# Rescheduling of the start and end of a four-layer hybrid kernel: input loads, adaLN modulation blocks, interleaved norm work, and the fused last down-projection, final norm and stores

A Trainium2 kernel in raw Bass for eight cores, reviewed for correctness before it was run.

## The reference

~~~python
import jax, jax.numpy as jnp
from jax import lax
import numpy as np
D_MODEL = 1024
BATCH = 8
SEQ = 2048
DEPTH = 4
N_MIXERS = 2
CONV_WIDTH = 3
ML_HEADS = 4
ML_V_DIM = D_MODEL // ML_HEADS
ML_QK_DIM = ML_V_DIM // 2
ML_QK_W = ML_HEADS * ML_QK_DIM
ML_V_W = ML_HEADS * ML_V_DIM
ML_IN_W = 2 * ML_QK_W + 2 * ML_V_W + 2 * ML_HEADS
ML_CHUNK = 64
GATE_SOFTCAP = 15.0
D_FF = ((8 * D_MODEL // 3 + 127) // 128) * 128
EPS = 1e-6
kernel_name = "hybrid_shortconv_mlstm_convffn_adaln"
def rms_norm(x, g):
    xf = x.astype(jnp.float32)
    y = xf * lax.rsqrt(jnp.mean(xf * xf, axis=-1, keepdims=True) + EPS)
    return (y * g.astype(jnp.float32)).astype(x.dtype)
def modulate(h, shift, scale):
    return h * (1 + scale[:, None, :]) + shift[:, None, :]
def causal_dwconv(x, w):
    k_w = w.shape[0]
    s = x.shape[1]
    xp = jnp.pad(x, ((0, 0), (k_w - 1, 0), (0, 0)))
    y = w[0] * xp[:, 0:s]
    for j in range(1, k_w):
        y = y + w[j] * xp[:, j:j + s]
    return y
def softcap(t):
    return GATE_SOFTCAP * jnp.tanh(t / GATE_SOFTCAP)
def short_conv_mixer(h, w_in, conv_w, w_out):
    bcu = h @ w_in
    gb, gc, u = jnp.split(bcu, 3, axis=-1)
    y = gb * causal_dwconv(gc * u, conv_w)
    return y @ w_out
def mlstm_chunkwise(q, k, v, ig, logf):
    bsz, nh, s, dk = q.shape
    dv = v.shape[-1]
    nc = s // ML_CHUNK
    def to_chunks(t):
        t = t.reshape((bsz, nh, nc, ML_CHUNK) + t.shape[3:])
        return jnp.moveaxis(t, 2, 0)
    causal = jnp.tril(jnp.ones((ML_CHUNK, ML_CHUNK), dtype=bool))
    def step(carry, inp):
        c_st, n_st, m_st = carry
        qc, kc, vc, ic, fc = inp
        b = jnp.cumsum(fc, axis=-1)
        d_log = b[..., :, None] - b[..., None, :] + ic[..., None, :]
        d_log = jnp.where(causal, d_log, -jnp.inf)
        inter = b + m_st[..., None]
        m_t = jnp.maximum(inter, jnp.max(d_log, axis=-1))
        p = jnp.exp(d_log - m_t[..., None])
        sc = jnp.einsum('bhtd,bhsd->bhts', qc, kc) * p
        a = jnp.exp(inter - m_t)
        num = a[..., None] * jnp.einsum('bhvd,bhtd->bhtv', c_st, qc) + jnp.einsum('bhts,bhsv->bhtv', sc, vc)
        den = a * jnp.einsum('bhd,bhtd->bht', n_st, qc) + jnp.sum(sc, axis=-1)
        hc = num / jnp.maximum(jnp.abs(den), jnp.exp(-m_t))[..., None]
        b_last = b[..., -1]
        w_log = b_last[..., None] - b + ic
        m_new = jnp.maximum(b_last + m_st, jnp.max(w_log, axis=-1))
        decay = jnp.exp(b_last + m_st - m_new)
        w = jnp.exp(w_log - m_new[..., None])
        c_new = decay[..., None, None] * c_st + jnp.einsum('bhs,bhsv,bhsd->bhvd', w, vc, kc)
        n_new = decay[..., None] * n_st + jnp.einsum('bhs,bhsd->bhd', w, kc)
        return (c_new, n_new, m_new), hc
    init = (jnp.zeros((bsz, nh, dv, dk), jnp.float32),
            jnp.zeros((bsz, nh, dk), jnp.float32),
            jnp.zeros((bsz, nh), jnp.float32))
    _, hs = lax.scan(step, init, (to_chunks(q), to_chunks(k), to_chunks(v), to_chunks(ig), to_chunks(logf)))
    return jnp.moveaxis(hs, 0, 2).reshape(bsz, nh, s, dv)
def mlstm_mixer(h, w_in, b_i, b_f, norm_g, w_out):
    bsz, s, _ = h.shape
    proj = h @ w_in
    q, k, v, o, ig, fg = jnp.split(
        proj, [ML_QK_W, 2 * ML_QK_W, 2 * ML_QK_W + ML_V_W, 2 * ML_QK_W + 2 * ML_V_W,
               2 * ML_QK_W + 2 * ML_V_W + ML_HEADS], axis=-1)
    def heads(t, d):
        return t.reshape(bsz, s, ML_HEADS, d).transpose(0, 2, 1, 3).astype(jnp.float32)
    qh = heads(q, ML_QK_DIM) * (ML_QK_DIM ** -0.5)
    kh = heads(k, ML_QK_DIM)
    vh = heads(v, ML_V_DIM)
    i_pre = softcap((ig + b_i).astype(jnp.float32)).transpose(0, 2, 1)
    logf = jax.nn.log_sigmoid(softcap((fg + b_f).astype(jnp.float32))).transpose(0, 2, 1)
    hh = mlstm_chunkwise(qh, kh, vh, i_pre, logf)
    hh = hh * lax.rsqrt(jnp.mean(hh * hh, axis=-1, keepdims=True) + EPS)
    hh = hh.transpose(0, 2, 1, 3).reshape(bsz, s, ML_V_W) * norm_g.astype(jnp.float32)
    y = (hh * jax.nn.sigmoid(o.astype(jnp.float32))).astype(h.dtype)
    return y @ w_out
def conv_ffn(h, w_up, conv_w, conv_b, w_down):
    u = causal_dwconv(h @ w_up, conv_w) + conv_b
    g, val = jnp.split(u, 2, axis=-1)
    return (jax.nn.silu(g) * val) @ w_down
def setup_inputs(seed: int = 0) -> dict:
    key = jax.random.key(seed)
    ks = jax.random.split(key, 24)
    n_sc = (DEPTH + 1) // 2
    n_ml = DEPTH // 2
    d = D_MODEL
    f32 = jnp.float32
    nrm = lambda k, shape, s: jax.random.normal(k, shape, f32) * s
    return {
        "x": nrm(ks[0], (BATCH, SEQ, d), 1.0),
        "c": nrm(ks[1], (BATCH, d), 1.0),
        "ada_w": nrm(ks[2], (DEPTH, d, 6 * d), 0.2 * d ** -0.5),
        "ada_b": nrm(ks[3], (DEPTH, 6 * d), 0.02),
        "norm_mix_g": 1.0 + nrm(ks[4], (DEPTH, d), 0.05),
        "norm_ffn_g": 1.0 + nrm(ks[5], (DEPTH, d), 0.05),
        "sc_w_in": nrm(ks[6], (n_sc, d, 3 * d), d ** -0.5),
        "sc_conv_w": nrm(ks[7], (n_sc, CONV_WIDTH, d), CONV_WIDTH ** -0.5),
        "sc_w_out": nrm(ks[8], (n_sc, d, d), d ** -0.5),
        "ml_w_in": nrm(ks[9], (n_ml, d, ML_IN_W), d ** -0.5),
        "ml_b_i": nrm(ks[10], (n_ml, ML_HEADS), 0.1),
        "ml_b_f": jnp.linspace(3.0, 6.0, ML_HEADS, dtype=f32)[None, :] + nrm(ks[11], (n_ml, ML_HEADS), 0.1),
        "ml_norm_g": 1.0 + nrm(ks[12], (n_ml, ML_V_W), 0.05),
        "ml_w_out": nrm(ks[13], (n_ml, ML_V_W, d), ML_V_W ** -0.5),
        "ffn_w_up": nrm(ks[14], (DEPTH, d, 2 * D_FF), d ** -0.5),
        "ffn_conv_w": nrm(ks[15], (DEPTH, CONV_WIDTH, 2 * D_FF), CONV_WIDTH ** -0.5),
        "ffn_conv_b": nrm(ks[16], (DEPTH, 2 * D_FF), 0.02),
        "ffn_w_down": nrm(ks[17], (DEPTH, D_FF, d), D_FF ** -0.5),
        "final_norm_g": 1.0 + nrm(ks[18], (d,), 0.05),
    }
def reference(x, c, ada_w, ada_b, norm_mix_g, norm_ffn_g, sc_w_in, sc_conv_w, sc_w_out,
              ml_w_in, ml_b_i, ml_b_f, ml_norm_g, ml_w_out, ffn_w_up, ffn_conv_w, ffn_conv_b,
              ffn_w_down, final_norm_g):
    cond = jax.nn.silu(c)
    for layer in range(DEPTH):
        mod = cond @ ada_w[layer] + ada_b[layer]
        sh1, sc1, g1, sh2, sc2, g2 = jnp.split(mod, 6, axis=-1)
        h = modulate(rms_norm(x, norm_mix_g[layer]), sh1, sc1)
        j = layer // N_MIXERS
        if layer % N_MIXERS == 0:
            y = short_conv_mixer(h, sc_w_in[j], sc_conv_w[j], sc_w_out[j])
        else:
            y = mlstm_mixer(h, ml_w_in[j], ml_b_i[j], ml_b_f[j], ml_norm_g[j], ml_w_out[j])
        x = x + (1 + g1)[:, None, :] * y
        h = modulate(rms_norm(x, norm_ffn_g[layer]), sh2, sc2)
        x = x + (1 + g2)[:, None, :] * conv_ffn(h, ffn_w_up[layer], ffn_conv_w[layer], ffn_conv_b[layer], ffn_w_down[layer])
    return rms_norm(x, final_norm_g)
~~~

## The kernel before

This version passed the check below.

Parts that the change does not touch are left out, as marked.

~~~python
import numpy as np
from contextlib import ExitStack
import concourse.bass as bass
import concourse.mybir as mybir
from concourse.bass_utils import run_bass_kernel_spmd
F32 = mybir.dt.float32
BF16 = mybir.dt.bfloat16
AF = mybir.ActivationFunctionType
ALU = mybir.AluOpType
DT_SIZE = {F32: 4, BF16: 2}
D = 1024
T = 2048
DEPTH = 4
DFF = 2816
NUP = 2 * DFF // 128
NCH = 8
HALF = 1024
TT = 512
NS = 4
EPS = 1e-6
HEADS = 4
DV = 256
DK = 128
W_BYTES = 71680
ML_IN = 3080
PL = 320
P_ADAB, P_NMG, P_NFG, P_MIX, P_FCW, P_FCB = 0, 48, 56, 64, 136, 268
P_C = DEPTH * PL
P_FNG = P_C + 8
NP_COLS = P_FNG + 8
# ... lines 31 to 64 left out
class Sched:
    ENGS = ("pe", "dve", "act", "pool", "sp")
    def __init__(self, nc, es):
        self.nc = nc
        self.es = es
        self.semobj = {e: es.enter_context(nc.semaphore("s_" + e)) for e in self.ENGS}
# ... lines 71 to 76 left out
    def dma_sem(self, name):
        self.semobj[name] = self.es.enter_context(self.nc.semaphore(name))
        self.dmacnt[name] = 0
        return name
    def _access(self, name, lo, hi, write, tok, deps):
        ivs = self.mem.get(name)
        if ivs is None:
# ... lines 84 to 118 left out
        self.mem[name] = merged
    def op(self, eng, fn, reads=(), writes=(), mark=True, dma=None, extra_deps=()):
        if dma is not None:
            self.dmacnt[dma] += 16
# ... lines 123 to 149 left out
        for k, v in deps.items():
# ... lines 151 to 158 left out
            self.seen[eng][k] = v
            waits.append((k, v))
        self.ops[eng].append((waits, fn, tok if (mark or dma is not None) else None))
        self.nops += 1
        return tok
    def wait_only(self, eng, toks):
        waits = []
        for k, v in toks:
            if self.seen[eng].get(k, 0) < v:
                self.seen[eng][k] = v
                waits.append((k, v))
        self.ops[eng].append((waits, None, None))
    def act(self, out, in_, func, **kw):
        reads = [in_] + [v for k, v in kw.items() if _isap(v) and k != "accum_out"]
        writes = [out] + ([kw["accum_out"]] if "accum_out" in kw else [])
        return self.op("act", lambda e: e.activation(out=out, in_=in_, func=func, **kw), reads, writes)
    def tt(self, out, in0, in1, op):
        return self.op("dve", lambda e: e.tensor_tensor(out=out, in0=in0, in1=in1, op=op), [in0, in1], [out])
    def tt_pool(self, out, in0, in1, op):
        return self.op("pool", lambda e: e.tensor_tensor(out=out, in0=in0, in1=in1, op=op), [in0, in1], [out])
    def copy_pool(self, out, in_):
# ... lines 180 to 184 left out
    def ts(self, out, in0, s1, s2, op0, op1=None):
# ... lines 186 to 188 left out
        return self.op("dve", lambda e: e.tensor_scalar(out=out, in0=in0, scalar1=s1, scalar2=s2, op0=op0, op1=op1), reads, [out])
    def copy(self, out, in_):
        return self.op("dve", lambda e: e.tensor_copy(out=out, in_=in_), [in_], [out])
    def ts_pool(self, out, in0, s1, s2, op0, op1):
# ... lines 193 to 199 left out
    def recip(self, out, in_):
        return self.op("dve", lambda e: e.reciprocal(out=out, in_=in_), [in_], [out])
    def mm(self, out, lhsT, rhs, start, stop, mark):
        return self.op("pe", lambda e: e.matmul(out, lhsT=lhsT, rhs=rhs, start=start, stop=stop),
                       [lhsT, rhs], [out], mark=mark)
    def group(self, out, lhs_list, rhs_list):
        n = len(lhs_list)
        for k in range(n):
            self.mm(out, lhs_list[k], rhs_list[k], k == 0, k == n - 1, k == n - 1)
    def transpose(self, out, in_, ident):
        return self.op("pe", lambda e: e.transpose(out, in_, ident), [in_, ident], [out])
    def dma(self, eng, out, in_, sem, writes=None, after=()):
        w = writes if writes is not None else ([] if _is_dram(out) else [out])
        r = [] if _is_dram(in_) else [in_]
# ... lines 214 to 235 left out
def build_program(layer_ids, final_norm=True):
# ... lines 237 to 241 left out
    dr["xT"] = nc.dram_tensor("xT", [D, T], F32, kind="ExternalInput").ap()
    dr["params"] = nc.dram_tensor("params", [128, NP_COLS], F32, kind="ExternalInput").ap()
    dr["consts"] = nc.dram_tensor("consts", [128, 512], F32, kind="ExternalInput").ap()
    dr["ada_w"] = nc.dram_tensor("ada_w", [nl, D, 6 * D], F32, kind="ExternalInput").ap()
    dr["ffn_w_up"] = nc.dram_tensor("ffn_w_up", [nl, D, 2 * DFF], F32, kind="ExternalInput").ap()
    dr["ffn_w_down"] = nc.dram_tensor("ffn_w_down", [nl, DFF, D], F32, kind="ExternalInput").ap()
    if sc_layers:
        dr["sc_w_in"] = nc.dram_tensor("sc_w_in", [len(sc_layers), D, 3 * D], F32, kind="ExternalInput").ap()
        dr["sc_w_out"] = nc.dram_tensor("sc_w_out", [len(sc_layers), D, D], F32, kind="ExternalInput").ap()
    if ml_layers:
        dr["ml_w_in"] = nc.dram_tensor("ml_w_in", [len(ml_layers), D, ML_IN], F32, kind="ExternalInput").ap()
        dr["ml_w_out"] = nc.dram_tensor("ml_w_out", [len(ml_layers), D, D], F32, kind="ExternalInput").ap()
    yT = nc.dram_tensor("yT", [D, T], F32, kind="ExternalOutput").ap()
    with ExitStack() as es:
        S = Sched(nc, es)
        def sb(name, shape, dt):
            return es.enter_context(nc.sbuf_tensor(name, shape, dt))
# ... lines 259 to 273 left out
        ps = es.enter_context(nc.psum_tensor("ps", [128, 8, 512], F32))
# ... lines 275 to 317 left out
        VS = cv_([3, HEADS, DV], BF16)
        KT = cv_([2, HEADS, 128], BF16)
        AT = cv_([2, HEADS, 128], BF16)
        JUNK = cv_([HEADS, DV], BF16)
        so_v = cv_([8, HALF], BF16)
        th_o = cv_([2, 512], F32)
        G1 = cv_([64], F32)
        TH = cv_([8, 8], F32)
# ... lines 326 to 329 left out
        EX = cv_([3, 8, 4], F32)
        exb = cv_([8, 4], BF16)
        DN = cv_([2, 4], F32)
        RR = cv_([2, 4], F32)
        SSQ = cv_([2, 4], F32)
        FV = cv_([2, 4], F32)
        C32 = cv_([HEADS, DV], F32)
        Cbf = cv_([HEADS, DV], BF16)
        n32 = cv_([HEADS], F32)
        nbf = cv_([HEADS], BF16)
        assert cv_.off <= norm_off
        ring_sem = [S.dma_sem("ring%d" % i) for i in range(NS)]
        ring2_sem = [S.dma_sem("ringb%d" % i) for i in range(NS)]
        ld_sem = [S.dma_sem("ld%d" % i) for i in range(2 * NCH)]
        misc_sem = S.dma_sem("ldmisc")
        misc2_sem = S.dma_sem("ldmisc2")
        cst_sem = [S.dma_sem("cst%d" % i) for i in range(3)]
        st_sem = S.dma_sem("st")
        S.dma("sp", params[:, :], dr["params"], misc_sem)
        S.dma("sp", consts[:, 0:128], dr["consts"][:, 128:256], misc2_sem)
        S.dma("sp", consts[:, 128:256], dr["consts"][:, 384:512], cst_sem[0])
        S.dma("pool", ident_bf[:, :], dr["consts"][:, 0:128], cst_sem[1])
        S.dma("pool", ones_bf[:, :], dr["consts"][:, 384:512], cst_sem[2])
        xTv = dr["xT"].rearrange("(c p) t -> p c t", p=128)
        for hf in range(2):
            for c in range(NCH):
                hs = slice(hf * HALF, (hf + 1) * HALF)
                S.dma("sp", x_sb[:, c, hs], xTv[:, c, hs], ld_sem[2 * c + hf],
                      after=[(ring_sem[3], 16)] if hf else ())
        for h in range(HEADS):
            S.copy(tri4[:, h, :], tri_f)
        S.act(condT[:, :], params[:, P_C:P_C + 8], AF.Silu)
        blocks = []
        state = {"issued": 0, "consumed": 0}
        def issue_next():
            i = state["issued"]
            src, kc, ncols = blocks[i]
            s = i % NS
            if isinstance(src, tuple):
                for n, part in enumerate(src):
                    cs = slice(n * ncols, (n + 1) * ncols)
                    S.dma("pool", ring[:, s, 0:kc, cs], part, (ring_sem, ring2_sem)[n][s], writes=[ring[:, s, :, cs]])
            else:
                S.dma("pool", ring[:, s, 0:kc, 0:ncols], src, ring_sem[s], writes=[ring[:, s, :, :]])
            state["issued"] += 1
        def wblock(w_ap, r0, nrows, c0, ncols):
            src = w_ap[r0:r0 + nrows, c0:c0 + ncols].rearrange("(kc p) n -> p kc n", p=128)
            blocks.append((src, nrows // 128, ncols))
            return len(blocks) - 1
        def wblock_two(w_ap, c0s, n):
            src = tuple(w_ap[0:D, c0:c0 + n].rearrange("(kc p) n -> p kc n", p=128) for c0 in c0s)
            blocks.append((src, D // 128, n))
            return len(blocks) - 1
        def use_block(bi, hold=0):
            assert bi == state["consumed"], (bi, state["consumed"])
            while state["issued"] < min(len(blocks), bi + NS - hold):
# ... lines 386 to 391 left out
        BANKS = (0, 1, 2, 3, 5, 6, 7)
        PAIRS = (0, 2, 6)
# ... lines 394 to 398 left out
        def next_pair():
# ... lines 400 to 402 left out
            return b
        def next_bank():
            b = min(BANKS, key=lambda p: bank_use[p])
            touch(b)
            return ps[:, b, :]
        def pcol(col):
            return params[:, col:col + 1]
        def wchunks(slot, m, nk=NCH):
            return [slot[:, k, m * 128:(m + 1) * 128] for k in range(nk)]
        def hcols(hf, sl):
            return [h_sb[:, hf, k, sl] for k in range(NCH)]
        def ada_parts(li):
            l = layer_ids[li]
            slot_l = l % 2
# ... lines 417 to 420 left out
            def consume(j, bi):
                slot = use_block(bi)
                for m in range(4):
                    q = 4 * j + m
                    S.group(psa[:, q:q + 1], wchunks(slot, m), [condT[:, k:k + 1] for k in range(NCH)])
                done_block(bi)
            def finalize(lo, hi):
                md = mods[:, slot_l, lo:hi]
                S.tt(md, psa[:, lo:hi], params[:, pb + P_ADAB + lo:pb + P_ADAB + hi], ALU.add)
                for (o_sc, o_g, pg) in ((8, 16, P_NMG), (32, 40, P_NFG)):
                    a_sc = mods[:, slot_l, o_sc:o_sc + 8]
                    a_g = mods[:, slot_l, o_g:o_g + 8]
                    if lo <= o_sc < hi:
                        S.stt(a_sc, a_sc, 1.0, params[:, pb + pg:pb + pg + 8], ALU.add, ALU.mult)
                    if lo <= o_g < hi:
                        S.ts(a_g, a_g, 1.0, None, ALU.add)
            return reg, consume, finalize
        ada0 = ada_parts(0)
        def ada_head():
            bis = [ada0[0](j) for j in range(4)]
            def run():
                for j, bi in enumerate(bis):
                    ada0[1](j, bi)
                ada0[2](0, 16)
            return run
        def rstd_from(pn, rsv):
            S.act(rsv, pn, AF.Ln, scale=1.0 / D, bias=eps_col)
            S.act(rsv, rsv, AF.Exp, scale=-0.5)
        def apply_step(hf, t2, c, gm_ap, sh_ap, on_pool=False):
            tok = slice(hf * HALF + t2 * TT, hf * HALF + (t2 + 1) * TT)
            tn = tmpn_v[:, c % 2, :]
            S.stt(tn, x_sb[:, c, tok], gm_ap[:, c:c + 1], rs_v[:, t2, :], ALU.mult, ALU.mult)
            dst = h_sb[:, hf, c, t2 * TT:(t2 + 1) * TT]
            if on_pool:
                S.ts_pool(dst, tn, sh_ap[:, c:c + 1], 1.0, ALU.add, ALU.mult)
            else:
                S.act(dst, tn, AF.Identity, bias=sh_ap[:, c:c + 1], scale=1.0)
        def norm_direct(hf, t2, dst):
            tok = slice(hf * HALF + t2 * TT, hf * HALF + (t2 + 1) * TT)
            for c in range(NCH):
                S.act(dst(c), x_sb[:, c, tok], AF.Square)
            pn = next_bank()
            S.group(pn, [ones_bf[:, :]] * NCH, [dst(c) for c in range(NCH)])
            rstd_from(pn, rs_v[:, t2, :])
        def norm_first(hf, gm_ap, sh_ap):
            def run():
                for t2 in range(2):
                    norm_direct(hf, t2, lambda c: h_sb[:, hf, c, t2 * TT:(t2 + 1) * TT])
                    for c in range(NCH):
                        apply_step(hf, t2, c, gm_ap, sh_ap)
            return run
        def final_step(hf, t2, c):
            tok = slice(hf * HALF + t2 * TT, hf * HALF + (t2 + 1) * TT)
            xs = x_sb[:, c, tok]
            S.stt(xs, xs, params[:, P_FNG + c:P_FNG + c + 1], rs_v[:, t2, :], ALU.mult, ALU.mult)
        class Side:
            def __init__(self, hf, gm_ap=None, sh_ap=None, dve_sum=False, pool_add=False):
                self.a, self.b = [], []
                self.dve_sum = dve_sum
                for t2 in range(2):
                    for c in range(NCH):
                        self.a.append(lambda t2=t2, c=c: self.square(hf, t2, c))
                for t2 in range(2):
                    self.b.append(lambda t2=t2: self.total(t2))
                    self.b.append(lambda t2=t2: rstd_from(self.pn, rs_v[:, t2, :]))
                for t2 in range(2):
                    for c in range(NCH):
                        if gm_ap is None:
                            self.b.append(lambda t2=t2, c=c: final_step(hf, t2, c))
                        else:
                            self.b.append(lambda t2=t2, c=c: apply_step(hf, t2, c, gm_ap, sh_ap, pool_add))
            def square(self, hf, t2, c):
                tok = slice(hf * HALF + t2 * TT, hf * HALF + (t2 + 1) * TT)
                if c == 0:
                    S.act(acc_v, x_sb[:, c, tok], AF.Square)
                else:
                    S.act(tmpn_v[:, c % 2, :], x_sb[:, c, tok], AF.Square)
# ... lines 498 to 502 left out
            def tick_a(self):
                if self.a:
                    self.a.pop(0)()
            def tick_b(self):
                if self.a:
                    self.a.pop(0)()
                elif self.b:
                    self.b.pop(0)()
            def rest(self):
                while self.a or self.b:
                    self.tick_b()
        def xupdate(pb_ap, mc, hf, t2, gate_ap):
            tok = slice(hf * HALF + t2 * TT, hf * HALF + (t2 + 1) * TT)
            xs = x_sb[:, mc, tok]
            S.stt(xs, pb_ap, gate_ap[:, mc:mc + 1], xs, ALU.mult, ALU.add)
        def conv3(dst, src, w_cols):
            w0, w1, w2 = w_cols
            n = HALF
            S.ts(dst, src[:, 2:2 + n], w2, None, ALU.mult)
            S.stt(dst, src[:, 1:1 + n], w1, dst, ALU.mult, ALU.add)
            S.stt(dst, src[:, 0:n], w0, dst, ALU.mult, ALU.add)
        def halo_in(dst2, halo_ap, hf):
            if hf == 0:
                S.memset(dst2, 0.0)
            else:
                S.copy(dst2, halo_ap)
        def outproj(wo, hf, md, side, rhs_fn, hooks=()):
            gate = md[:, 16:24]
            slots = [use_block(bi, hold=i) for i, bi in enumerate(wo)]
            for t2 in range(2):
                for cg in range(2):
                    for m in range(4):
                        mc = 4 * cg + m
                        pb_ap = next_bank()
                        S.group(pb_ap, wchunks(slots[cg], m), [rhs_fn(k, t2) for k in range(NCH)])
                        xupdate(pb_ap, mc, hf, t2, gate)
                        if t2 * 8 + mc < len(hooks) and hooks[t2 * 8 + mc]:
                            hooks[t2 * 8 + mc]()
                        side.tick_b()
            side.rest()
            for bi in wo:
                done_block(bi)
        def shortconv_phase(li, hf, md, side):
            l = layer_ids[li]
            j = sc_layers.index(l)
            pb = l * PL
            w_in = dr["sc_w_in"][j]
            seq = []
            first = li == 0 and hf == 0
            naj = [4]
            def with_ada(entry):
                aj = naj[0] if first else None
                if li == 0 and hf == 1 and naj[0] in (5, 8):
                    aj = 10 + (naj[0] == 8)
                naj[0] += 1
                seq.append(entry + (aj, None if aj is None else ada0[0](aj)))
            for i in range(2):
                for a in range(2):
                    f0 = 4 * i + 2 * a
                    with_ada(("a", f0, wblock_two(w_in, (D + f0 * 128, 2 * D + f0 * 128), 256)))
                with_ada(("b", 4 * i, wblock(w_in, 0, D, 512 * i, 512)))
            wo = [wblock(dr["sc_w_out"][j], 0, D, 512 * cg, 512) for cg in range(2)]
            def run():
                ngrp = [0]
                def tick(kind):
                    ngrp[0] += 1
                    if ngrp[0] > 10 if first else kind != "a" or ngrp[0] % 2 == 0:
                        side.tick_b()
                for kind, f0, bi, aj, abi in seq:
                    slot = use_block(bi)
                    if kind == "a":
                        for m2 in range(2):
                            f = f0 + m2
                            m = f % 4
                            halo_in(sc_pr[:, m, 0:2], halo_pr[:, f, :], hf)
                            for t2 in range(2):
                                hs = slice(t2 * TT, (t2 + 1) * TT)
                                pb_ap = next_bank()
                                S.group(pb_ap, wchunks(slot, m2), hcols(hf, hs))
                                S.act(sc_gc[:, m, hs], pb_ap, AF.Copy)
                                tick("a")
                            for t2 in range(2):
                                pb_ap = next_bank()
                                S.group(pb_ap, wchunks(slot, 2 + m2), hcols(hf, slice(t2 * TT, (t2 + 1) * TT)))
                                S.tt(sc_pr[:, m, 2 + t2 * TT:2 + (t2 + 1) * TT], pb_ap, sc_gc[:, m, t2 * TT:(t2 + 1) * TT], ALU.mult)
                                tick("a")
                            conv3(sc_cv[:, m, :], sc_pr[:, m, :], [pcol(pb + P_MIX + jj * 8 + f) for jj in range(3)])
                            S.copy(halo_pr[:, f, :], sc_pr[:, m, 1024:1026])
                    else:
                        for m in range(4):
                            for t2 in range(2):
                                hs = slice(t2 * TT, (t2 + 1) * TT)
                                pb_ap = next_bank()
                                S.group(pb_ap, wchunks(slot, m), hcols(hf, hs))
                                S.tt(yb_sc[:, f0 + m, hs], pb_ap, sc_cv[:, m, hs], ALU.mult)
                                tick("b")
                    done_block(bi)
                    if abi is not None:
                        ada0[1](aj, abi)
                        if aj == 11:
                            ada0[2](40, 48)
                if first:
                    ada0[2](16, 40)
                outproj(wo, hf, md, side, lambda k, t2: yb_sc[:, k, t2 * TT:(t2 + 1) * TT])
            return run
        def ffn_phase(li, hf, md, ada_li, side):
            l = layer_ids[li]
            pb = l * PL
            w_up = dr["ffn_w_up"][li]
            w_dn = dr["ffn_w_down"][li]
            todo = []
            if ada_li is not None:
                ada = ada_parts(ada_li[0])
                todo += [(ada, ada_li[1] + n) for n in range(6)]
            spots = (2, 4, 6, 8, 14, 16)
            seq = []
            nblk = [0]
            def with_ada(entry):
                nblk[0] += 1
                extra = None
                if nblk[0] in spots and todo:
                    a, aj = todo.pop(0)
                    extra = (a, aj, a[0](aj))
                seq.append((entry, extra))
            for i in range(6):
                ncols = 512 if i < 5 else 256
                with_ada(("v", i, ncols, wblock(w_up, 0, D, DFF + 512 * i, ncols)))
                with_ada(("g", i, ncols, wblock(w_up, 0, D, 512 * i, ncols)))
            nup = len(seq)
            for cg in range(2):
                for kb in range(3):
                    nk = 8 if kb < 2 else 6
                    with_ada((cg, kb, nk, wblock(w_dn, kb * 1024, nk * 128, cg * 512, 512)))
            assert not todo
            def ada_step(extra):
                if extra is None:
                    return
                a, aj, abi = extra
                a[1](aj, abi)
                if aj in (5, 11):
                    a[2](24 * (aj // 6), 24 * (aj // 6) + 24)
            def run():
                wcol = [params[:, pb + P_FCW + t * NUP:pb + P_FCW + (t + 1) * NUP] for t in range(3)]
                if hf == 1:
                    S.tt(corr_u[:, :, 0], halo_u[:, 0, :], wcol[0], ALU.mult)
                    S.tt(corr_u[:, :, 1], halo_u[:, 1, :], wcol[1], ALU.mult)
                    S.tt(corr_u[:, :, 0], corr_u[:, :, 0], corr_u[:, :, 1], ALU.add)
                    S.tt(corr_u[:, :, 1], halo_u[:, 1, :], wcol[0], ALU.mult)
                pend = []
                def flush():
                    while pend:
                        acc, av, jj = pend.pop(0)
                        S.act(acc, acc, AF.Silu)
                        S.tt_pool(actv[:, jj, :], acc, av, ALU.mult)
                for (kind, i, ncols, bi), extra in seq[:nup]:
                    slot = use_block(bi)
                    for m in range(ncols // 128):
                        jj = 4 * i + m
                        q = jj + (22 if kind == "v" else 0)
                        w0, w1, w2 = [pcol(pb + P_FCW + t * NUP + q) for t in range(3)]
                        bc = pcol(pb + P_FCB + q)
                        pr = next_pair()
                        for t2 in range(2):
                            hs = slice(t2 * TT, (t2 + 1) * TT)
                            S.group(ps[:, pr + t2, :], wchunks(slot, m), hcols(hf, hs))
                        acc = accv[:, m, :] if kind == "v" else accg[:, jj % 3, :]
                        o = pr * 512
                        S.act(acc, psf[:, o:o + 1024], AF.Identity, scale=w2, bias=bc)
                        if hf == 0:
                            S.act(halo_u[:, :, q], psf[:, o + 1022:o + 1024], AF.Copy)
                        flush()
                        S.stt(acc[:, 1:1024], psf[:, o:o + 1023], w1, acc[:, 1:1024], ALU.mult, ALU.add)
                        S.stt(acc[:, 2:1024], psf[:, o:o + 1022], w0, acc[:, 2:1024], ALU.mult, ALU.add)
                        if hf == 1:
                            S.tt(acc[:, 0:2], acc[:, 0:2], corr_u[:, q, :], ALU.add)
                        if kind == "g":
                            pend.append((acc, accv[:, m, :], jj))
                            if i > 0:
                                side.tick_a()
                    done_block(bi)
                    ada_step(extra)
                flush()
                gate = md[:, 40:48]
                for di, ((cg, kb, nk, bi), extra) in enumerate(seq[nup:]):
                    slot = use_block(bi)
                    for m in range(4):
                        mc = 4 * cg + m
                        for t2 in range(2):
                            hs = slice(t2 * TT, (t2 + 1) * TT)
                            pb_ap = next_bank()
                            S.group(pb_ap, wchunks(slot, m, nk), [actv[:, kb * 8 + k, hs] for k in range(nk)])
                            xupdate(pb_ap, mc, hf, t2, gate)
                            if di > 0 and t2 == 1:
                                side.tick_b()
                    done_block(bi)
                    ada_step(extra)
                side.rest()
            return run
        def mlstm_phase(li, hf, md, side):
            l = layer_ids[li]
            j = ml_layers.index(l)
            pb = l * PL
            w_in = dr["ml_w_in"][j]
            b_g = wblock(w_in, 0, D, 3072, 8)
            b_q = wblock(w_in, 0, D, 0, 512)
            b_k = wblock(w_in, 0, D, 512, 512)
            b_v = [wblock(w_in, 0, D, 1024 + 512 * i, 512) for i in range(2)]
            b_o = [wblock(w_in, 0, D, 2048 + 512 * i, 512) for i in range(2)]
            wo = [wblock(dr["ml_w_out"][j], 0, D, 512 * cg, 512) for cg in range(2)]
            def run():
                if hf == 0:
                    for t in (C32, Cbf, n32, nbf):
                        S.memset(t, 0.0)
                    S.memset(sig[:, 0, :], 0.0)
                else:
                    S.copy(sig[:, 0, :], sig[:, 8, :])
                slot = use_block(b_g)
                pg = next_bank()[:, 0:64]
                for c8 in range(8):
                    S.group(pg[:, c8 * 8:(c8 + 1) * 8], hcols(hf, slice(c8 * 128, (c8 + 1) * 128)),
                            [slot[:, k, 0:8] for k in range(NCH)])
                done_block(b_g)
                S.tt(G1, pg, params[:, pb + P_MIX + 8:pb + P_MIX + 72], ALU.add)
                S.act(TH.rearrange("p c g -> p (c g)"), G1, AF.Tanh, scale=1.0 / 15.0)
                S.act(E4, TH[:, :, 4:8], AF.Exp, scale=-15.0)
                S.act(Lp, E4, AF.Ln, bias=one_col, scale=1.0)
                S.ts(IGt, TH[:, :, 0:4], 15.0, None, ALU.mult)
                def proj_dmajor(which, slot):
                    for m in range(HEADS):
                        for t2 in range(2):
                            hs = slice(t2 * TT, (t2 + 1) * TT)
                            pb_ap = next_bank()
                            S.group(pb_ap, wchunks(slot, m), hcols(hf, hs))
                            d_ = yb_ml[:, t2 * 4:(t2 + 1) * 4, (m if which == "q" else 4 + m), :]
                            src = pb_ap.rearrange("p (a b) -> p a b", a=4)
                            S.act(d_, src, AF.Copy, scale=(DK ** -0.5 if which == "q" else 1.0))
                            side.tick_b()
                            if which == "q":
                                side.tick_b()
                proj_dmajor("q", use_block(b_q))
                done_block(b_q)
                pcum = ps[:, 4, 64:96].rearrange("p (c h) -> p c h", c=8)
                ptot = ps[:, 4, 96:128].rearrange("p (c h) -> p c h", c=8)
                Lf = Lp.rearrange("p c h -> p (c h)")
                S.mm(ps[:, 4, 64:96], tri_f, Lf, True, True, True)
                S.mm(ps[:, 4, 96:128], ones_f, Lf, True, True, True)
                S.ts(sig[:, 1:9, :], ptot, 0.5, None, ALU.mult)
                S.tt(X3[:, 0], pcum, sig[:, 1:9, :], ALU.subtract)
                S.tt(X3[:, 1], IGt, X3[:, 0], ALU.add)
                S.stt(X3[:, 2], sig[:, 1:9, :], -1.0, sig[:, 0:8, :], ALU.mult, ALU.subtract)
                S.act(EX.rearrange("p a c h -> p (a c h)"), X3.rearrange("p a c h -> p (a c h)"), AF.Exp)
                S.copy(exb, EX[:, 1])
                proj_dmajor("k", use_block(b_k))
                done_block(b_k)
                v_slot = [use_block(b_v[0]), use_block(b_v[1], hold=1)]
                o_slot = [use_block(b_o[0], hold=2), use_block(b_o[1], hold=3)]
                pS = ps[:, 0, :].rearrange("p (h t) -> p h t", h=HEADS)
                pT = ps[:, 1, :].bitcast(BF16)
                pNum = ps[:, 2:4, :].rearrange("p b (h v) -> p (b h) v", h=2)
                pSm = ps[:, 4, :]
                pP = ps[:, 5, :].rearrange("p (h v) -> p h v", h=2)
                vb = [0]
                def cbf_step(c, h):
                    S.ts_pool(Cbf[:, h, :], C32[:, h, :], EX[:, 2, c, h:h + 1], 1.0, ALU.mult, ALU.mult)
                def nbf_step(c):
                    S.tt(nbf, n32, EX[:, 2, c, :], ALU.mult)
                def step_s(c):
                    for h in range(HEADS):
                        S.mm(pS[:, h, :], yb_ml[:, c, 4 + h, :], yb_ml[:, c, h, :], True, True, h == HEADS - 1)
                    S.tt(AT[:, c % 2], pS, tri4[:, :, :], ALU.mult)
                def step_k(c):
                    for h in range(HEADS):
                        S.transpose(pT[:, h * 128:(h + 1) * 128], yb_ml[:, c, 4 + h, :], ident_bf[:, :])
                    S.act(KT[:, c % 2].rearrange("p h d -> p (h d)"), pT[:, 0:512], AF.Copy)
                def step_v(c, i):
                    pb_ap = ps[:, 6 + vb[0] % 2, :]
# ... lines 779 to 875 left out
                for b in (5, 0, 1, 2, 3):
                    touch(b)
                hooks = [(lambda c=c: step_t(c, (0, 1, 2, 3)[c - 4])) for c in range(4, 8)]
                hooks = [h_ for hk in hooks for h_ in (hk, None)]
                outproj(wo, hf, md, side, lambda k, t2: yb_ml[:, t2 * 4:(t2 + 1) * 4, k, :], hooks)
            return run
        eps_col = sb("eps_col", [128, 1], F32)
        one_col = sb("one_col", [128, 1], F32)
        S.memset(eps_col[:, :], EPS)
        S.memset(one_col[:, :], 1.0)
        mhalf = sb("mhalf", [128, HEADS], F32)
        S.memset(mhalf[:, :], -0.5)
        mhalf = mhalf[:, :]
        eps_col = eps_col[:, :]
        one_col = one_col[:, :]
        def norm_cols(l, which):
            md = mods[:, l % 2, :]
            return (md[:, 8:16], md[:, 0:8]) if which == 1 else (md[:, 32:40], md[:, 24:32])
        sequence = [ada_head(), norm_first(0, *norm_cols(layer_ids[0], 1))]
        for li, l in enumerate(layer_ids):
            md = mods[:, l % 2, :]
            mixer = shortconv_phase if l % 2 == 0 else mlstm_phase
            ml = l % 2 == 1
            sequence.append(mixer(li, 0, md, Side(1, *norm_cols(l, 1), dve_sum=True, pool_add=ml)))
            sequence.append(mixer(li, 1, md, Side(0, *norm_cols(l, 2), dve_sum=True, pool_add=ml)))
            last = li + 1 == nl
            for hf in range(2):
                if hf == 0:
                    side = Side(1, *norm_cols(l, 2))
                elif not last:
                    side = Side(0, *norm_cols(layer_ids[li + 1], 1))
                else:
                    side = Side(0)
                sequence.append(ffn_phase(li, hf, md, None if last else (li + 1, 6 * hf), side))
        for item in sequence:
            item()
        yTv = yT.rearrange("(c p) t -> p c t", p=128)
        for c in range(NCH):
            S.dma("sp", yTv[:, c, 0:HALF], x_sb[:, c, 0:HALF], st_sem)
        for t2 in range(2):
            norm_direct(1, t2, lambda c: h_sb[:, 1, c, 0:TT])
            for c in range(NCH):
                final_step(1, t2, c)
        tok_last = None
        for c in range(NCH):
            tok_last = S.dma("sp", yTv[:, c, HALF:T], x_sb[:, c, HALF:T], st_sem)
        S.wait_only("sp", [tok_last])
        S.emit()
        nc._sched_stats = S.stats
    return nc
def _consts():
    c = np.zeros((128, 512), np.float32)
    c[:, 0:128] = np.eye(128, dtype=np.float32)
    j = np.arange(128)[:, None]
    t = np.arange(128)[None, :]
    c[:, 128:256] = (j <= t).astype(np.float32)
# ... lines 932 to 937 left out
def _params_for_core(b, inp):
    P = np.zeros((128, NP_COLS), np.float32)
    for l in range(DEPTH):
        pb = l * PL
        j = l // 2
        P[:, pb + P_ADAB:pb + P_ADAB + 48] = _chunked(inp["ada_b"][l])
# ... lines 944 to 948 left out
        else:
            P[:, pb + P_MIX:pb + P_MIX + 8] = _chunked(inp["ml_norm_g"][j])
            bif = np.concatenate([np.asarray(inp["ml_b_i"][j], np.float32), np.asarray(inp["ml_b_f"][j], np.float32)])
            P[:, pb + P_MIX + 8:pb + P_MIX + 72] = np.tile(bif, 8)[None, :]
# ... lines 953 to 958 left out
_PROG_CACHE = {}
def _get_prog(layer_ids, final_norm):
    key = (tuple(layer_ids), final_norm)
    if key not in _PROG_CACHE:
        _PROG_CACHE[key] = build_program(list(layer_ids), final_norm)
    return _PROG_CACHE[key]
def _launch(layer_ids, final_norm, xT_list, inp, params_list, consts):
    nc = _get_prog(layer_ids, final_norm)
    l0, l1 = layer_ids[0], layer_ids[-1] + 1
# ... lines 968 to 989 left out
LAUNCH_GROUPS = [[0, 1, 2, 3]]
# ... lines 991 to 1001 left out
~~~

## The change

The change shortens the head and tail of the kernel. The first norm overlaps the first modulation blocks, x loads in three pieces, the last two gated, and the first short-conv block interleaves four PSUM groups. Layer 0's and layer 1's modulation blocks are spread over later phases, up to where each piece is needed. The last FFN prefetches two down-projection blocks into the free half of `h_sb`, works token tile by token tile, and overlaps the final norm and the stores with the matmuls.

~~~diff
--- before.py
+++ after.py
@@ -339,9 +339,10 @@
         nbf = cv_([HEADS], BF16)
         assert cv_.off <= norm_off
         ring_sem = [S.dma_sem("ring%d" % i) for i in range(NS)]
         ring2_sem = [S.dma_sem("ringb%d" % i) for i in range(NS)]
-        ld_sem = [S.dma_sem("ld%d" % i) for i in range(2 * NCH)]
+        ld_sem = [S.dma_sem("ld%d" % i) for i in range(3 * NCH)]
+        dn_sem = [S.dma_sem("dn%d" % i) for i in range(2)]
         misc_sem = S.dma_sem("ldmisc")
         misc2_sem = S.dma_sem("ldmisc2")
         cst_sem = [S.dma_sem("cst%d" % i) for i in range(3)]
         st_sem = S.dma_sem("st")
@@ -350,13 +351,11 @@
         S.dma("sp", consts[:, 128:256], dr["consts"][:, 384:512], cst_sem[0])
         S.dma("pool", ident_bf[:, :], dr["consts"][:, 0:128], cst_sem[1])
         S.dma("pool", ones_bf[:, :], dr["consts"][:, 384:512], cst_sem[2])
         xTv = dr["xT"].rearrange("(c p) t -> p c t", p=128)
-        for hf in range(2):
+        for n, (lo, hi, gate_) in enumerate(((0, TT, ()), (TT, HALF, [(ring_sem[3], 16)]), (HALF, T, [(ring_sem[1], 32)]))):
             for c in range(NCH):
-                hs = slice(hf * HALF, (hf + 1) * HALF)
-                S.dma("sp", x_sb[:, c, hs], xTv[:, c, hs], ld_sem[2 * c + hf],
-                      after=[(ring_sem[3], 16)] if hf else ())
+                S.dma("sp", x_sb[:, c, lo:hi], xTv[:, c, lo:hi], ld_sem[NCH * n + c], after=gate_)
         for h in range(HEADS):
             S.copy(tri4[:, h, :], tri_f)
         S.act(condT[:, :], params[:, P_C:P_C + 8], AF.Silu)
         blocks = []
@@ -438,11 +437,14 @@
         ada0 = ada_parts(0)
         def ada_head():
             bis = [ada0[0](j) for j in range(4)]
             def run():
+                norm_stats(0, 0)
                 for j, bi in enumerate(bis):
                     ada0[1](j, bi)
                 ada0[2](0, 16)
+                for c in range(NCH):
+                    apply_step(0, 0, c, *norm_cols(layer_ids[0], 1))
             return run
         def rstd_from(pn, rsv):
             S.act(rsv, pn, AF.Ln, scale=1.0 / D, bias=eps_col)
             S.act(rsv, rsv, AF.Exp, scale=-0.5)
@@ -461,19 +463,22 @@
                 S.act(dst(c), x_sb[:, c, tok], AF.Square)
             pn = next_bank()
             S.group(pn, [ones_bf[:, :]] * NCH, [dst(c) for c in range(NCH)])
             rstd_from(pn, rs_v[:, t2, :])
-        def norm_first(hf, gm_ap, sh_ap):
-            def run():
-                for t2 in range(2):
-                    norm_direct(hf, t2, lambda c: h_sb[:, hf, c, t2 * TT:(t2 + 1) * TT])
-                    for c in range(NCH):
-                        apply_step(hf, t2, c, gm_ap, sh_ap)
-            return run
+        def norm_stats(hf, t2):
+            norm_direct(hf, t2, lambda c: h_sb[:, hf, c, t2 * TT:(t2 + 1) * TT])
         def final_step(hf, t2, c):
             tok = slice(hf * HALF + t2 * TT, hf * HALF + (t2 + 1) * TT)
             xs = x_sb[:, c, tok]
             S.stt(xs, xs, params[:, P_FNG + c:P_FNG + c + 1], rs_v[:, t2, :], ALU.mult, ALU.mult)
+        yTv = yT.rearrange("(c p) t -> p c t", p=128)
+        stores = []
+        def store(c, lo, hi):
+            stores.append(S.dma("sp", yTv[:, c, lo:hi], x_sb[:, c, lo:hi], st_sem))
+        def final_sum(t2):
+            pn = next_bank()
+            S.group(pn, [ones_bf[:, :]] * NCH, [h_sb[:, 1, c, t2 * TT:(t2 + 1) * TT] for c in range(NCH)])
+            rstd_from(pn, rs_v[:, t2, :])
         class Side:
             def __init__(self, hf, gm_ap=None, sh_ap=None, dve_sum=False, pool_add=False):
                 self.a, self.b = [], []
                 self.dve_sum = dve_sum
@@ -548,13 +553,13 @@
             pb = l * PL
             w_in = dr["sc_w_in"][j]
             seq = []
             first = li == 0 and hf == 0
-            naj = [4]
+            naj = [0]
             def with_ada(entry):
-                aj = naj[0] if first else None
-                if li == 0 and hf == 1 and naj[0] in (5, 8):
-                    aj = 10 + (naj[0] == 8)
+                aj = None
+                if li == 0:
+                    aj = ({2: 4, 4: 5} if hf == 0 else {0: 6, 1: 7, 2: 8, 3: 9}).get(naj[0])
                 naj[0] += 1
                 seq.append(entry + (aj, None if aj is None else ada0[0](aj)))
             for i in range(2):
                 for a in range(2):
@@ -565,13 +570,39 @@
             def run():
                 ngrp = [0]
                 def tick(kind):
                     ngrp[0] += 1
-                    if ngrp[0] > 10 if first else kind != "a" or ngrp[0] % 2 == 0:
+                    if li == 0 and (ngrp[0] > 20 if first else ngrp[0] > 8):
+                        side.tick_b()
+                    elif li > 0 and (kind != "a" or ngrp[0] % 2 == 0):
                         side.tick_b()
                 for kind, f0, bi, aj, abi in seq:
                     slot = use_block(bi)
-                    if kind == "a":
+                    if kind == "a" and first and f0 == 0:
+                        halo_in(sc_pr[:, 0, 0:2], halo_pr[:, 0, :], hf)
+                        halo_in(sc_pr[:, 1, 0:2], halo_pr[:, 1, :], hf)
+                        for t2 in range(2):
+                            hs = slice(t2 * TT, (t2 + 1) * TT)
+                            pbs = [next_bank() for _ in range(4)]
+                            if t2 == 0:
+                                for n in range(4):
+                                    S.group(pbs[n], wchunks(slot, n), hcols(hf, hs))
+                            else:
+                                norm_stats(0, 1)
+                                for k in range(NCH):
+                                    apply_step(0, 1, k, *norm_cols(l, 1))
+                                for k in range(NCH):
+                                    for n in range(4):
+                                        S.mm(pbs[n], slot[:, k, n * 128:(n + 1) * 128], h_sb[:, hf, k, hs], k == 0, k == NCH - 1, k == NCH - 1)
+                            for m in range(2):
+                                S.act(sc_gc[:, m, hs], pbs[m], AF.Copy)
+                            for m in range(2):
+                                S.tt(sc_pr[:, m, 2 + t2 * TT:2 + (t2 + 1) * TT], pbs[2 + m], sc_gc[:, m, hs], ALU.mult)
+                        for m in range(2):
+                            conv3(sc_cv[:, m, :], sc_pr[:, m, :], [pcol(pb + P_MIX + jj * 8 + m) for jj in range(3)])
+                            S.copy(halo_pr[:, m, :], sc_pr[:, m, 1024:1026])
+                        ngrp[0] += 8
+                    elif kind == "a":
                         for m2 in range(2):
                             f = f0 + m2
                             m = f % 4
                             halo_in(sc_pr[:, m, 0:2], halo_pr[:, f, :], hf)
@@ -598,23 +629,27 @@
                                 tick("b")
                     done_block(bi)
                     if abi is not None:
                         ada0[1](aj, abi)
-                        if aj == 11:
-                            ada0[2](40, 48)
-                if first:
-                    ada0[2](16, 40)
+                        if aj in (5, 9):
+                            ada0[2](*((16, 24) if aj == 5 else (24, 40)))
                 outproj(wo, hf, md, side, lambda k, t2: yb_sc[:, k, t2 * TT:(t2 + 1) * TT])
             return run
         def ffn_phase(li, hf, md, ada_li, side):
             l = layer_ids[li]
             pb = l * PL
             w_up = dr["ffn_w_up"][li]
             w_dn = dr["ffn_w_down"][li]
             todo = []
+            if li == 0 and hf == 0:
+                todo += [(ada0, 10), (ada0, 11)]
             if ada_li is not None:
                 ada = ada_parts(ada_li[0])
-                todo += [(ada, ada_li[1] + n) for n in range(6)]
+                n0 = 4 if ada_li[1] == 6 and li == 0 else ada_li[1]
+                n1 = 4 if ada_li[1] == 0 and li == 0 else ada_li[1] + 6
+                if n1 == 12 and li == 0:
+                    n1 = 10
+                todo += [(ada, n) for n in range(n0, n1)]
             spots = (2, 4, 6, 8, 14, 16)
             seq = []
             nblk = [0]
             def with_ada(entry):
@@ -628,21 +663,36 @@
                 ncols = 512 if i < 5 else 256
                 with_ada(("v", i, ncols, wblock(w_up, 0, D, DFF + 512 * i, ncols)))
                 with_ada(("g", i, ncols, wblock(w_up, 0, D, 512 * i, ncols)))
             nup = len(seq)
+            tail = li + 1 == nl and hf == 1
             for cg in range(2):
                 for kb in range(3):
                     nk = 8 if kb < 2 else 6
+                    if tail and cg == 0 and kb < 2:
+                        continue
                     with_ada((cg, kb, nk, wblock(w_dn, kb * 1024, nk * 128, cg * 512, 512)))
             assert not todo
             def ada_step(extra):
                 if extra is None:
                     return
                 a, aj, abi = extra
                 a[1](aj, abi)
-                if aj in (5, 11):
+                if a is ada0:
+                    if aj == 11:
+                        a[2](40, 48)
+                elif li == 0:
+                    if aj in (3, 9):
+                        a[2](*((0, 16) if aj == 3 else (16, 40)))
+                elif aj in (5, 11):
                     a[2](24 * (aj // 6), 24 * (aj // 6) + 24)
             def run():
+                early = []
+                if tail:
+                    for i in range(2):
+                        dst = h_sb[:, 0, 4 * i:4 * i + 4, :].rearrange("p c n -> p (c n)").rearrange("p (k n) -> p k n", k=8)
+                        S.dma("pool", dst, w_dn[i * 1024:(i + 1) * 1024, 0:512].rearrange("(kc p) n -> p kc n", p=128), dn_sem[i])
+                        early.append(dst)
                 wcol = [params[:, pb + P_FCW + t * NUP:pb + P_FCW + (t + 1) * NUP] for t in range(3)]
                 if hf == 1:
                     S.tt(corr_u[:, :, 0], halo_u[:, 0, :], wcol[0], ALU.mult)
                     S.tt(corr_u[:, :, 1], halo_u[:, 1, :], wcol[1], ALU.mult)
@@ -682,8 +732,44 @@
                     done_block(bi)
                     ada_step(extra)
                 flush()
                 gate = md[:, 40:48]
+                if tail:
+                    slots = early + [use_block(seq[nup + i][0][3], hold=i) for i in range(4)]
+                    for t2 in range(2):
+                        hs = slice(t2 * TT, (t2 + 1) * TT)
+                        for mc in range(NCH):
+                            w = [slots[3 * (mc // 4) + k // 8][:, k % 8, (mc % 4) * 128:(mc % 4 + 1) * 128] for k in range(22)]
+                            pb_ap = next_bank()
+                            S.group(pb_ap, w, [actv[:, k, hs] for k in range(22)])
+                            xupdate(pb_ap, mc, hf, t2, gate)
+                            S.act(h_sb[:, 1, mc, hs], x_sb[:, mc, HALF + t2 * TT:HALF + (t2 + 1) * TT], AF.Square)
+                            if t2 == 0:
+                                for _ in range(3):
+                                    side.tick_b()
+                            else:
+                                if mc == 0:
+                                    side.rest()
+                                    for c in range(NCH):
+                                        store(c, 0, HALF)
+                                    final_sum(0)
+                                else:
+                                    final_step(1, 0, mc - 1)
+                                    store(mc - 1, HALF, HALF + TT)
+                                if mc >= 5:
+                                    S.act(x_sb[:, mc, HALF + TT:T], x_sb[:, mc, HALF + TT:T], AF.Copy, scale=pcol(P_FNG + mc))
+                    final_sum(1)
+                    final_step(1, 0, NCH - 1)
+                    store(NCH - 1, HALF, HALF + TT)
+                    for mc in (0, 5, 1, 2, 6, 3, 7, 4):
+                        if mc < 5:
+                            final_step(1, 1, mc)
+                        else:
+                            xs = x_sb[:, mc, HALF + TT:T]
+                            S.tt_pool(xs, xs, rs_v[:, 1, :], ALU.mult)
+                    for mc in (0, 5, 1, 2, 6, 3, 4, 7):
+                        store(mc, HALF + TT, T)
+                    return
                 for di, ((cg, kb, nk, bi), extra) in enumerate(seq[nup:]):
                     slot = use_block(bi)
                     for m in range(4):
                         mc = 4 * cg + m
@@ -691,9 +777,9 @@
                             hs = slice(t2 * TT, (t2 + 1) * TT)
                             pb_ap = next_bank()
                             S.group(pb_ap, wchunks(slot, m, nk), [actv[:, kb * 8 + k, hs] for k in range(nk)])
                             xupdate(pb_ap, mc, hf, t2, gate)
-                            if di > 0 and t2 == 1:
+                            if t2 == 1:
                                 side.tick_b()
                     done_block(bi)
                     ada_step(extra)
                 side.rest()
@@ -703,10 +789,16 @@
             j = ml_layers.index(l)
             pb = l * PL
             w_in = dr["ml_w_in"][j]
             b_g = wblock(w_in, 0, D, 3072, 8)
+            late = ada_parts(li) if li == 1 and hf == 0 else None
+            b_late = []
             b_q = wblock(w_in, 0, D, 0, 512)
+            if late:
+                b_late.append(late[0](10))
             b_k = wblock(w_in, 0, D, 512, 512)
+            if late:
+                b_late.append(late[0](11))
             b_v = [wblock(w_in, 0, D, 1024 + 512 * i, 512) for i in range(2)]
             b_o = [wblock(w_in, 0, D, 2048 + 512 * i, 512) for i in range(2)]
             wo = [wblock(dr["ml_w_out"][j], 0, D, 512 * cg, 512) for cg in range(2)]
             def run():
@@ -740,8 +832,10 @@
                             if which == "q":
                                 side.tick_b()
                 proj_dmajor("q", use_block(b_q))
                 done_block(b_q)
+                if late:
+                    late[1](10, b_late[0])
                 pcum = ps[:, 4, 64:96].rearrange("p (c h) -> p c h", c=8)
                 ptot = ps[:, 4, 96:128].rearrange("p (c h) -> p c h", c=8)
                 Lf = Lp.rearrange("p c h -> p (c h)")
                 S.mm(ps[:, 4, 64:96], tri_f, Lf, True, True, True)
@@ -753,8 +847,11 @@
                 S.act(EX.rearrange("p a c h -> p (a c h)"), X3.rearrange("p a c h -> p (a c h)"), AF.Exp)
                 S.copy(exb, EX[:, 1])
                 proj_dmajor("k", use_block(b_k))
                 done_block(b_k)
+                if late:
+                    late[1](11, b_late[1])
+                    late[2](40, 48)
                 v_slot = [use_block(b_v[0]), use_block(b_v[1], hold=1)]
                 o_slot = [use_block(b_o[0], hold=2), use_block(b_o[1], hold=3)]
                 pS = ps[:, 0, :].rearrange("p (h t) -> p h t", h=HEADS)
                 pT = ps[:, 1, :].bitcast(BF16)
@@ -890,9 +987,9 @@
         one_col = one_col[:, :]
         def norm_cols(l, which):
             md = mods[:, l % 2, :]
             return (md[:, 8:16], md[:, 0:8]) if which == 1 else (md[:, 32:40], md[:, 24:32])
-        sequence = [ada_head(), norm_first(0, *norm_cols(layer_ids[0], 1))]
+        sequence = [ada_head()]
         for li, l in enumerate(layer_ids):
             md = mods[:, l % 2, :]
             mixer = shortconv_phase if l % 2 == 0 else mlstm_phase
             ml = l % 2 == 1
@@ -908,19 +1005,9 @@
                     side = Side(0)
                 sequence.append(ffn_phase(li, hf, md, None if last else (li + 1, 6 * hf), side))
         for item in sequence:
             item()
-        yTv = yT.rearrange("(c p) t -> p c t", p=128)
-        for c in range(NCH):
-            S.dma("sp", yTv[:, c, 0:HALF], x_sb[:, c, 0:HALF], st_sem)
-        for t2 in range(2):
-            norm_direct(1, t2, lambda c: h_sb[:, 1, c, 0:TT])
-            for c in range(NCH):
-                final_step(1, t2, c)
-        tok_last = None
-        for c in range(NCH):
-            tok_last = S.dma("sp", yTv[:, c, HALF:T], x_sb[:, c, HALF:T], st_sem)
-        S.wait_only("sp", [tok_last])
+        S.wait_only("sp", [stores[-1]])
         S.emit()
         nc._sched_stats = S.stats
     return nc
 def _consts():
~~~

## The check

The check is the build for the chip, then a run in the instruction-level simulator with its race detector on. The run must end, and the outputs must be finite and agree with the reference within bounds. The ways it can end:

A. it passes
B. a data race: two accesses to the same memory (SBUF, PSUM or DRAM) that nothing orders, a PSUM bank conflict among them
C. a semaphore race: a wait that different increments can meet, or an increment or clear that is not ordered with a wait and can change what the wait sees
D. deadlock or hang: instructions wait on each other for ever, whether the build finds the cycle, the simulator stops, or the run times out
E. NaN or inf turns up in an output or on the way
F. wrong values: finite, but they differ from the reference by more than the check allows
G. a read of memory that was never written or still holds another tile's data, or an access out of bounds
H. the build refuses the kernel: no space, an operand or instruction that the hardware rules do not allow, or a check of the builder such as low-precision accumulation
I. the chip stops the program with an error

## The review, before the run

`Sched` derives its waits from reads and writes in trace order. It can order a read after an earlier write, but it cannot supply a value that is traced later. Each moved producer must therefore still be traced before its consumers.

**Modulation columns, layer 0.**
- Columns 0:16 are finalized in `ada_head` before `apply_step`. Safe.
- Columns 16:24 are finalized at aj 5, after entry 4 of the first half, before `outproj` reads `md[:, 16:24]`. Safe.
- Columns 40:48 are finalized in the first FFN at block spot 4. The down-projection starts at block 13. Safe.
- Columns 24:40 were finalized before the first half's `outproj`. They now come from aj 6..9 in the second half, at `{0: 6, 1: 7, 2: 8, 3: 9}`. `finalize(24, 40)` is traced after entry 3's `done_block`.

The consumer of 24:40 is `Side(0, *norm_cols(l, 2), ...)`, which runs inside that same second-half phase. It ticks when `ngrp[0] > 8`.

Every entry makes 8 ticks: kind "a" is 2 x (2 + 2), kind "b" is 4 x 2. The side queue is 16 squares, then total, rstd, total, rstd, then 16 `apply_step` calls.
- Entry 1 (`ngrp` 9..16): squares 0..7.
- Entry 2 (17..24): squares 8..15.
- Entry 3 (25..32): 25..28 are the two totals and two rstds; 29..32 are `apply_step` for t2=0, c=0..3.
- After 32: `ada0[1](9, abi)`, then `ada0[2](24, 40)`.

Four apply steps are thus traced before the finalize. They read `gm_ap[:, c:c + 1]` = `mods[:, 0, 32+c]` and `sh_ap` = `mods[:, 0, 24+c]`. Only columns 0:24 of slot 0 have been written by then, and no visible line clears `mods`. The simulator fills unwritten SBUF with NaN. `S.stt(tn, x_sb..., gm_ap..., rs_v...)` then writes NaN to `tmpn_v`, `AF.Identity` carries it into `h_sb[:, 0, 0..3, 0:512]`, and the FFN contracts over those chunks. The later write of `mods` is only a WAR dependency, so nothing races. A threshold of 12 would have put the first apply step at `ngrp` 33. This place deserves the least trust.

**Modulation columns, layer 1.** Blocks 0..3 finalize 0:16 in FFN half 0, blocks 4..9 finalize 16:40 in half 1, and late blocks 10 and 11 finalize 40:48 in the mLSTM phase. All precede their uses. Each FFN todo list before the last layer has six items for six spots. The block declaration order matches the `use_block` order, including b_q, late 10, b_k, late 11.

**Load gates.** Block 5 is the second block on ring slot 1, so `(ring_sem[1], 32)` is met by blocks 1 and 5. Block 5 waits only for PE to finish block 1. That work needs the ungated `[0, TT)` load and not the gated half. There is no cycle.

**Interleaved matmuls.** Four `next_bank()` calls followed by the norm's call give five distinct banks out of seven. Each group has its own bank, so a `start` cannot clear another's bits. Unmarked matmuls precede the marked k=7 ones in PE order.

**Tail.** `h_sb[:, 0, 4i:4i+4, :]` holds 4096 bf16 columns, which is 8 x 512. Its earlier readers are tracked, and each prefetch has its own semaphore. The slot index `3 * (mc // 4) + k // 8` matches the order of the six blocks. The side queue has 18 `tick_a` calls for 16 squares, then 24 ticks for 20 items. The last tile covers mc 0..4 by `final_step` and 5..7 by a gain on ACT followed by a Pool multiply. There are 24 stores on `st_sem`, and the last token is 384, so the final wait covers all of them.

**Residual doubts.** `AF.Copy` with a pointer scale is new in the visible code. The late modulation groups share bank 4 with `pcum` and `ptot`. If the hidden tracker orders PSUM by bank, that is safe.

Whether the failure is reported as NaN or as an unwritten read depends on the tool. NaN fill makes the first more likely. A hidden clear of `mods` would turn it into wrong values.

A 5%, B 3%, C 1%, D 2%, E 49%, G 31%, F 6%, H 2%, I 1%

Forecast: E

## The result

The version read memory that it had not written, or went out of bounds.

~~~text
RuntimeError: Attempt to read data for sbuf tensor mods (id: 15) accessed memory that's uninitialized
~~~

## The repair

A later version passed the same check. Against the failing version:

~~~diff
--- before.py
+++ after.py
@@ -565,19 +565,19 @@
                 for a in range(2):
                     f0 = 4 * i + 2 * a
                     with_ada(("a", f0, wblock_two(w_in, (D + f0 * 128, 2 * D + f0 * 128), 256)))
                 with_ada(("b", 4 * i, wblock(w_in, 0, D, 512 * i, 512)))
             wo = [wblock(dr["sc_w_out"][j], 0, D, 512 * cg, 512) for cg in range(2)]
             def run():
                 ngrp = [0]
                 def tick(kind):
                     ngrp[0] += 1
-                    if li == 0 and (ngrp[0] > 20 if first else ngrp[0] > 8):
+                    if li == 0 and (ngrp[0] > 20 if first else ngrp[0] > 14):
                         side.tick_b()
                     elif li > 0 and (kind != "a" or ngrp[0] % 2 == 0):
                         side.tick_b()
                 for kind, f0, bi, aj, abi in seq:
                     slot = use_block(bi)
                     if kind == "a" and first and f0 == 0:
                         halo_in(sc_pr[:, 0, 0:2], halo_pr[:, 0, :], hf)
                         halo_in(sc_pr[:, 1, 0:2], halo_pr[:, 1, :], hf)
                         for t2 in range(2):
~~~

## Why

**The fault.** The change moved the block that completes `mods` columns 24:40 into a later phase. It also started the side work that reads those columns too early in that same phase.

Before the change, `ada0[2](16, 40)` was traced in the first half of layer 0, before that half's `outproj`. After it, the second half carries blocks 6 to 9 through `{0: 6, 1: 7, 2: 8, 3: 9}`. `ada0[2](*((16, 24) if aj == 5 else (24, 40)))` for aj 9 is traced only after all the matmul groups of entry 3.

The reader is the side object of the same phase, `Side(0, *norm_cols(l, 2), dve_sum=True, pool_add=ml)`. Its scale is `md[:, 32:40]` and its shift is `md[:, 24:32]`. The line `ngrp[0] > 8` lets it run from the ninth tick on.

The count for the second half:
- Each entry ticks 8 times.
- Entry 0 covers `ngrp` 1 to 8, and nothing is popped.
- Entries 1 and 2 cover 9 to 24 and pop the 16 squares.
- Entry 3 covers 25 to 32. It pops two totals and two `rstd_from` calls at 25 to 28, then four `apply_step` calls at 29 to 32.
- After tick 32 come `ada0[1](9, abi)` and the finalize of 24:40.

So at `ngrp` 29 the statement `S.stt(tn, x_sb[:, c, tok], gm_ap[:, c:c + 1], rs_v[:, t2, :], ALU.mult, ALU.mult)` runs with c = 0 and reads column 32 of slot 0. Only columns 0:24 of that slot had been finalized. `Sched` builds waits from accesses already traced, so it has no earlier write to wait for. The simulator refuses the read: "sbuf tensor mods (id: 15) accessed memory that's uninitialized".

**The repair.** One line changes: `ngrp[0] > 8` becomes `ngrp[0] > 14`. The first pop moves to `ngrp` 15. The squares take 15 to 30, and the first total and rstd take 31 and 32. The finalize is traced next. The second total and rstd take 33 and 34, and the first `apply_step` falls at 35, after the write.

This is a cure. The columns now hold their values before they are read, and `Sched` has a recorded write from which to derive the order. The later version passed, values included. By the same arithmetic 12 is the smallest threshold that works, with the first apply step at 33 (not run).

The cure rests on counting. Nothing ties the finalize to the side queue, so another change of the tick rate or of the block placement could bring the fault back.

The term `ngrp[0] > 20 if first` stands on the same line but is unchanged and has no part in the fault. The input loads, the interleaved matmul groups, the late blocks of layer 1 and the fused tail are all unchanged between the failing and the passing version.

**Not settled.** The message names the tensor but neither the column nor the instruction. Column 32 at `ngrp` 29 comes from the count. The one-line repair supports it.

## On a chip

It would do harm: four channel chunks of the first 512 tokens of `h_sb` would be scaled and shifted by whatever bytes those `mods` columns held, and the first FFN would contract over them, giving wrong or non-finite results without a stop of its own. This rests on the code; nothing shown says what unwritten SBUF holds on a chip, and no chip run is shown.

## The review in hindsight

The review found the cause exactly. It counted the second-half ticks, placed four apply steps at `ngrp` 29 to 32 before `finalize(24, 40)`, and noted that a threshold of 12 would have been enough. It then chose E and left G at 31%.

The step that went wrong is "NaN fill makes the first more likely". It followed the value from `S.stt` through `tmpn_v` into `h_sb` and the FFN, and judged that propagation the likelier first report. It said that the report depends on the tool, yet gave more weight to a simulator that lets the read of unwritten bytes through. In order of events the read of `mods` comes before any NaN is written to `tmpn_v`, so a tool that checks reads stops there. The defect the review had itself described, a read of columns no instruction had written, is case G by name.

The parts it called safe (load gates, bank use, block order, tail slots, store count) are unchanged in the version that passed.

## What to carry to other kernels

When a producer is moved later in a schedule whose side work is paced by a counter, count the ticks to the first consumer and compare that number with the place where the producer is now traced. A scheduler that derives waits from recorded accesses orders a read only after writes already traced, and a read traced before its first write has nothing to wait for. When such a read touches memory never written, the simulator may stop at the read itself, as it did here, before any NaN spreads.
